# A change to a kernel

A Trainium2 kernel in Tile. Each change is traced through the code before it is run; then its result is given, and at the end why.

## The inputs

From the reference program:

~~~python
D_MODEL = 1024
BATCH = 1
SEQ = 1024
DEPTH = 1
DEC_BATCH = 8
DEC_SEQ = 1
PAST_LEN = 4096
PAGE_SIZE = 128
GDN_HEADS = 8
GDN_DK = 128
GDN_DV = 128
GDN_CONV = 4
GDN_CHUNK = 64
GDN_QK = GDN_HEADS * GDN_DK
GDN_V = GDN_HEADS * GDN_DV
GDN_CONV_CH = 2 * GDN_QK + GDN_V
SWA_Q_HEADS = 16
SWA_KV_HEADS = 4
SWA_GROUP = SWA_Q_HEADS // SWA_KV_HEADS
SWA_HD = 64
SWA_Q = SWA_Q_HEADS * SWA_HD
SWA_KV = SWA_KV_HEADS * SWA_HD
WINDOW = 128
D_FF = 2816
FFN_CONV = 3
IN_WIDTHS = (GDN_CONV_CH, GDN_V, GDN_HEADS, GDN_HEADS, SWA_Q, SWA_KV, SWA_KV, D_MODEL, D_MODEL)
IN_WIDTH = GDN_CONV_CH + GDN_V + 2 * GDN_HEADS + SWA_Q + 2 * SWA_KV + 2 * D_MODEL
EPS = 1e-6
kernel_name = "hybrid_gdn_swa_convffn_adaln_step"
_drawn_inputs = setup_inputs
def setup_inputs(seed: int = 0) -> dict:
    key = jax.random.key(seed)
    ks = jax.random.split(key, 32)
    f32 = jnp.float32
    D = D_MODEL
    def nrm(k, shape, s=1.0):
        return jax.random.normal(k, shape, f32) * s
    dt = jnp.exp(jax.random.uniform(ks[12], (DEPTH, GDN_HEADS), f32, math.log(1e-3), math.log(1e-1)))
    return {
        'x_prompt': nrm(ks[0], (BATCH, SEQ, D)),
        'x_sample': nrm(ks[1], (DEC_BATCH, DEC_SEQ, D)),
        'c_prompt': nrm(ks[2], (BATCH, D)),
        'c_sample': nrm(ks[3], (DEC_BATCH, D)),
        'state_gdn_S': nrm(ks[4], (DEPTH, DEC_BATCH, GDN_HEADS, GDN_DK, GDN_DV), 0.1),
        'state_gdn_conv': nrm(ks[5], (DEPTH, DEC_BATCH, GDN_CONV - 1, GDN_CONV_CH)),
        'cache_swa_k': nrm(ks[6], (DEPTH, DEC_BATCH, WINDOW, SWA_KV_HEADS, SWA_HD)),
        'cache_swa_v': nrm(ks[7], (DEPTH, DEC_BATCH, WINDOW, SWA_KV_HEADS, SWA_HD)),
        'state_ffn_conv': nrm(ks[8], (DEPTH, DEC_BATCH, FFN_CONV - 1, D_FF)),
        'w_mod': nrm(ks[9], (DEPTH, D, 6 * D), 0.5 * D ** -0.5),
        'b_mod': nrm(ks[10], (DEPTH, 6 * D), 0.02),
        'norm1_w': 1.0 + nrm(ks[11], (DEPTH, D), 0.05),
        'norm2_w': 1.0 + nrm(ks[13], (DEPTH, D), 0.05),
        'w_in': nrm(ks[14], (DEPTH, D, IN_WIDTH), D ** -0.5),
        'gdn_conv_w': nrm(ks[15], (DEPTH, GDN_CONV, GDN_CONV_CH), GDN_CONV ** -0.5),
        'gdn_a_log': jnp.log(jax.random.uniform(ks[16], (DEPTH, GDN_HEADS), f32, 1.0, 16.0)),
        'gdn_dt_bias': dt + jnp.log(-jnp.expm1(-dt)),
        'gdn_onorm_w': 1.0 + nrm(ks[17], (DEPTH, GDN_DV), 0.05),
        'w_gdn_out': nrm(ks[18], (DEPTH, GDN_V, D), GDN_V ** -0.5),
        'swa_sinks': nrm(ks[19], (DEPTH, SWA_Q_HEADS)),
        'w_swa_out': nrm(ks[20], (DEPTH, SWA_Q, D), SWA_Q ** -0.5),
        'w_o': nrm(ks[21], (DEPTH, D, D), D ** -0.5),
        'w_ffn_gate': nrm(ks[22], (DEPTH, D, D_FF), D ** -0.5),
        'w_ffn_up': nrm(ks[23], (DEPTH, D, D_FF), D ** -0.5),
        'ffn_conv_w': nrm(ks[24], (DEPTH, FFN_CONV, D_FF), FFN_CONV ** -0.5),
        'ffn_conv_b': nrm(ks[25], (DEPTH, D_FF), 0.02),
        'w_ffn_down': nrm(ks[26], (DEPTH, D_FF, D), D_FF ** -0.5),
        'final_norm_w': 1.0 + nrm(ks[27], (D,), 0.05),
    }
def setup_inputs(seed=0):
    import zlib
    import numpy as np
    out = dict(_drawn_inputs(seed))
    spreads = {}
    factors = {'gdn_onorm_w': 8.0, 'swa_sinks': 8.0, 'ffn_conv_b': 8.0}
    for name, (base, spread) in spreads.items():
        noise = np.random.default_rng([zlib.crc32(name.encode()), seed]).standard_normal(out[name].shape)
        drawn = base * np.exp(spread * noise) if base else spread * noise
        out[name] = __import__('jax').numpy.asarray(drawn.astype(out[name].dtype))
    for name, factor in factors.items():
        out[name] = (out[name] * factor).astype(out[name].dtype)
    return out
~~~

## The kernel

This version passes the check below. Parts that the changes do not touch are left out, as marked.

~~~python
from contextlib import ExitStack
import concourse.bass as bass
import concourse.tile as tile
from concourse import mybir
from concourse.masks import make_identity
from concourse._compat import with_exitstack
F32 = mybir.dt.float32
F32R = mybir.dt.float32r
U32 = mybir.dt.uint32
AF = mybir.ActivationFunctionType
ALU = mybir.AluOpType
AX = mybir.AxisListType
PSUM = bass.MemoryType.PSUM
DRAM = bass.MemoryType.DRAM
P = 128
NP = 1024
NS = 8
NT = NP + NS
KC = 8
H = 8
NCH = 8
FT = 22
CONV_W = 3072
EPS = 1e-6
NEG = -1e30
PARTS = [(0, 384), (384, 384), (768, 264)]
COL_GATE, COL_BETA, COL_SQ = 3072, 4096, 4112
COL_SK, COL_SV, COL_GA, COL_GB = 5136, 5392, 5648, 6672
def bc(ap, dim, n):
    a = ap.unsqueeze(dim)
    shape = list(a.shape)
    shape[dim] = n
    return a.broadcast_to(shape)
class Step:
    def __init__(self, ctx, tc, I, O):
        self.ctx, self.tc, self.nc, self.I, self.O = ctx, tc, tc.nc, I, O
        self.cp = self.pool("cp", 1)
        self.dr = self.pool("dr", 1, DRAM)
        self.b1 = self.pool("b1", 1)
        self.wp = self.pool("wp", 2)
        self.pmm = self.pool("pmm", 3, PSUM)
        self.n, self.bufs = 0, {}
        self.lo_engine = None
        self.filler = iter(())
    def pool(self, name, bufs, space=None, ctx=None):
        kw = {} if space is None else {"space": space}
        return (ctx or self.ctx).enter_context(self.tc.tile_pool(name=name, bufs=bufs, **kw))
    def t(self, pool, shape, tag, dt=F32, bufs=None):
        self.n += 1
        bufs = self.bufs.setdefault((id(pool), tag), bufs)
        kw = {} if bufs is None else {"bufs": bufs}
        return pool.tile(shape, dt, tag=tag, name=f"{tag}_{self.n}", **kw)
    def const(self, shape, name, dt=F32):
        return self.cp.tile(shape, dt, tag=name, name=name)
    def constants(self):
# ... lines 56 to 58 left out
        self.ones = self.const([P, P], "ones")
        nc.gpsimd.memset(self.ones, 1.0)
        self.triu = self.const([P, P], "triu")
        nc.gpsimd.affine_select(out=self.triu, in_=self.ones, pattern=[[1, P]], compare_op=ALU.is_ge,
                                fill=0.0, base=0, channel_multiplier=-1)
        self.tril = self.const([P, P], "tril")
        nc.gpsimd.affine_select(out=self.tril, in_=self.ones, pattern=[[-1, P]], compare_op=ALU.is_ge,
                                fill=0.0, base=0, channel_multiplier=1)
        self.trilu = self.const([P, P], "trilu", U32)
        nc.vector.tensor_copy(self.trilu, self.tril)
        self.stril = self.const([P, P], "stril")
        nc.gpsimd.affine_select(out=self.stril, in_=self.ones, pattern=[[-1, P]], compare_op=ALU.is_gt,
                                fill=0.0, base=0, channel_multiplier=1)
        self.mhalf = self.const([P, 1], "mhalf")
        nc.gpsimd.memset(self.mhalf, -0.5)
        self.phalf = self.const([P, 1], "phalf")
        nc.gpsimd.memset(self.phalf, 0.5)
    def power(self, out, in_, expo):
        e = expo[:in_.shape[0], :]
        self.nc.gpsimd.tensor_tensor(out, in_, e.broadcast_to(list(in_.shape)), op=ALU.pow)
    def split(self, hi, lo, x, eng=None):
        self.nc.scalar.activation(hi, x, AF.Copy)
        (eng or self.nc.vector).tensor_tensor(lo, x, hi.bitcast(F32), op=ALU.subtract)
    def load_w(self, src, width=P, pool=None, bufs=None):
        pool = pool or self.wp
        raw = self.t(pool, [P, KC, width], "wraw", bufs=bufs)
        self.nc.sync.dma_start(raw, src.rearrange("(k p) c -> p k c", p=P))
        hi = self.t(pool, [P, KC, width], "whi", F32R, bufs=bufs and 2)
        lo = self.t(pool, [P, KC, width], "wlo", F32R, bufs=bufs and 2)
        self.split(hi, lo, raw, self.lo_engine)
        return hi, lo
    def win(self, col, width=P):
        return self.load_w(self.I["w_in"][0][:, col:col + width], width)
    def project(self, w, X, evac, parts=(0, 1, 2)):
        whi, wlo = w
        for t in parts:
            n = PARTS[t][1]
            ps = self.t(self.pmm, [P, 512], "mm")[:, :n]
            xh, xl = X[t]
            for k in range(KC):
                self.mm3(ps, whi[:, k, :], wlo[:, k, :], xh[:, k, :], xl[:, k, :], k == 0, k == KC - 1)
            evac(t, ps)
    def mm3(self, ps, whi, wlo, xhi, xlo, first, last):
        mm = self.nc.tensor.matmul
        mm(ps, whi, xhi, start=first, stop=False)
        mm(ps, whi, xlo, start=False, stop=False)
        mm(ps, wlo, xhi, start=False, stop=last)
    def new_parts(self):
        return [(self.t(self.b1, [P, KC, n], f"b1h{t}", F32R), self.t(self.b1, [P, KC, n], f"b1l{t}", F32R))
                for t, (_, n) in enumerate(PARTS)]
    def transpose(self, out, in_):
        p = in_.shape[0]
        self.nc.tensor.transpose(out, in_, self.ident[:p, :p])
    def vectors(self, pool, psum):
        nc, I = self.nc, self.I
# ... lines 114 to 123 left out
        ps = self.t(psum, [P, 512], "tr")
# ... lines 125 to 136 left out
    def conditioning(self, pool, psum):
        nc, I = self.nc, self.I
# ... lines 139 to 145 left out
        ps = self.t(psum, [P, KC, 9], "tr")
# ... lines 147 to 155 left out
        self.mT = self.const([P, 48, 9], "mT")
    def modulation(self, pool, psum, rowtag, tag, lo, wpool=None, bufs=None):
        nc = self.nc
        ps = self.t(psum, [18, 4, P], tag)
        for i in range(4):
            hi, lw = self.load_w(self.I["w_mod"][0][:, (lo + i) * P:(lo + i + 1) * P], pool=wpool, bufs=bufs)
            for k in range(KC):
                nc.tensor.matmul(ps[:, i, :], self.c2[:, 0, k, :], hi[:, k, :], start=k == 0, stop=False)
                nc.tensor.matmul(ps[:, i, :], self.c2[:, 1, k, :], lw[:, k, :], start=False, stop=k == KC - 1)
        rows = self.t(pool, [18, 4, P], rowtag)
        nc.vector.tensor_copy(rows, ps)
        ps = self.t(psum, [P, 4, 18], tag)
        for i in range(4):
            self.transpose(ps[:, i, :], rows[:, i, :])
        m = self.mT[:, lo:lo + 4, :]
        nc.vector.tensor_tensor(m, ps[:, :, 0:9], bc(self.bmod[:, lo:lo + 4], 2, 9), op=ALU.add)
        nc.vector.tensor_tensor(m, m, ps[:, :, 9:18], op=ALU.add)
    def norm_scale(self, name, sc, w):
        a = self.const([P, KC, 9], name)
        self.nc.vector.scalar_tensor_tensor(a, self.mT[:, sc:sc + 8, :], 1.0, bc(w, 2, 9), op0=ALU.add, op1=ALU.mult)
        return a
    def token_norm(self, pool, src, p):
        nc = self.nc
        x = self.t(pool, [P, NP], "x", bufs=4)
        nc.sync.dma_start(x[:p, :], src)
        sq = self.t(pool, [P, NP], "sq", bufs=1)
        ss = self.t(pool, [P, 2], "ss", bufs=3)
        nc.scalar.activation(sq[:p, :], x[:p, :], AF.Square, accum_out=ss[:p, 0:1])
        nc.vector.tensor_scalar(ss[:p, 0:1], ss[:p, 0:1], 1.0 / NP, EPS, op0=ALU.mult, op1=ALU.add)
        self.power(ss[:p, 1:2], ss[:p, 0:1], self.mhalf)
        nc.vector.tensor_scalar_mul(x[:p, :], x[:p, :], ss[:p, 1:2])
        return x
    def norm_part(self, pool, psum, t):
        nc, I = self.nc, self.I
        lo, n = PARTS[t]
# ... lines 191 to 215 left out
        nc, I = self.nc, self.I
        whi, wlo = self.win(COL_BETA, 16)
        ch = self.t(pool, [16, NT], "bach")
        for t, (lo, n) in enumerate(PARTS):
# ... lines 220 to 224 left out
        raw = self.t(psum, [P, 9, 16], "tr")
# ... lines 226 to 261 left out
        ps = self.t(psum, [P, 512], "tr")
# ... lines 263 to 267 left out
        ed = self.t(pool, [P, H, NCH], "ed")
# ... lines 269 to 288 left out
    def attention(self, pool, psum):
        nc, I = self.nc, self.I
# ... lines 291 to 297 left out
        V = self.t(pool, [P, NCH, 256], "V", bufs=1)
        for i in range(2):
            w = self.win(COL_SV + i * P)
            vch = self.t(pool, [P, NT], "vch", bufs=1)
            self.project(w, h, lambda t, ps: nc.scalar.copy(vch[:, PARTS[t][0]:PARTS[t][0] + PARTS[t][1]], ps))
            nc.gpsimd.tensor_copy(vx[:, i, :], vch[:, NP:])
            for c0 in (0, 4):
                tp = self.t(psum, [P, 4, P], "pt")
                for c in range(4):
                    self.transpose(tp[:, c, :], vch[:, (c0 + c) * P:(c0 + c + 1) * P])
                nc.vector.tensor_copy(V[:, c0:c0 + 4, i * P:(i + 1) * P], tp)
        nc.sync.dma_start(self.O[8][0, 0].rearrange("w g d -> w (g d)"), V[:, 7, :])
        for i in range(2):
            self.attention_pair(pool, psum, i, V, sink, kx)
        tp = self.t(psum, [P, 2, P], "pt")
        for i in range(2):
            self.transpose(tp[:, i, :], kx[:, i, 0:P])
        ko = self.t(pool, [P, 256], "ko", bufs=1)
        nc.vector.tensor_copy(ko, tp.rearrange("p a b -> p (a b)"))
        nc.sync.dma_start(self.O[6][0, 0].rearrange("w g d -> w (g d)"), ko)
        self.sample_attention(pool, psum, sink, kx, vx)
    def attention_pair(self, pool, psum, i, V, sink, kx):
        nc = self.nc
        h = self.h
        KH = [self.t(pool, [P, NP], "kh", F32R, bufs=2) for _ in range(2)]
        KL = [self.t(pool, [P, NP], "kl", F32R, bufs=2) for _ in range(2)]
        def k_out(t, ps):
            lo, n = PARTS[t]
            np_ = min(n, NP - lo)
            for s in range(2):
                a, b = slice(s * 64, s * 64 + 64), slice(64 - s * 64, 128 - s * 64)
                src = ps[a, :np_]
                hi = KH[s][a, lo:lo + np_]
                nc.scalar.activation(hi, src, AF.Copy)
                nc.scalar.activation(KH[s][b, lo:lo + np_], src, AF.Copy)
                nc.vector.tensor_tensor(KL[s][a, lo:lo + np_], src, hi.bitcast(F32), op=ALU.subtract)
                nc.vector.tensor_tensor(KL[s][b, lo:lo + np_], src, hi.bitcast(F32), op=ALU.subtract)
            if t == 2:
                nc.vector.tensor_copy(kx[:, i, :], ps[:, P:P + 136])
        self.project(self.win(COL_SK + i * P), h, k_out)
        for s in range(2):
            g = 2 * i + s
            Q = []
            for j in range(2):
                qt = 2 * g + j
                Qp = [self.t(pool, [P, NP], "qst", F32R, bufs=4) for _ in range(2)]
                Q += Qp
                def q_out(t, ps, Qp=Qp, qt=qt):
                    lo, n = PARTS[t]
                    np_ = min(n, NP - lo)
                    for r in range(2):
                        a, b = slice(r * 64, r * 64 + 64), slice(64 - r * 64, 128 - r * 64)
                        hi = Qp[r][a, lo:lo + np_]
                        nc.scalar.activation(hi, ps[a, :np_], AF.Copy, scale=0.125)
                        nc.vector.scalar_tensor_tensor(Qp[r][b, lo:lo + np_], ps[a, :np_], 0.125, hi.bitcast(F32),
                                                       op0=ALU.mult, op1=ALU.subtract)
                    if t == 2:
                        nc.vector.tensor_scalar_mul(self.qs[:, qt, :], ps[:, 256:264], 0.125)
                self.project(self.win(COL_SQ + qt * P), h, q_out)
            ob = [self.t(pool, [P, NP], "obt", bufs=3) for _ in range(2)]
            for n in range(NCH):
                self.attention_block(pool, psum, g, n, Q, KH[s], KL[s], V, sink[:, 4 * g:4 * g + 4], ob)
                if n % 2:
                    self.fill()
            for j in range(2):
                nc.sync.dma_start(self.ob[2 * g + j][:, 0:NP], ob[j])
    def attention_block(self, pool, psum, g, n, Q, KH, KL, V, sink, ob):
        nc = self.nc
        E = self.t(pool, [P, 4, P], "E", bufs=3)
        lo = max(0, n - 1) * P
# ... lines 368 to 413 left out
        nc, I = self.nc, self.I
# ... lines 415 to 452 left out
        ps = self.t(psum, [P, P], "ot")
# ... lines 454 to 466 left out
        nc.scalar.activation(pr, ps, AF.Exp, bias=sk[:, 3:4], accum_out=sk[:, 4:5])
# ... lines 468 to 470 left out
        ps = self.t(psum, [P, P], "ot")
# ... lines 472 to 484 left out
    def delta_setup(self):
        nc = self.nc
        self.oa = self.t(self.dr, [8, P, NT], "oa")
        self.zl = self.const([P, 24, 11], "zl")
        self.sgs = self.const([P, H, NS], "sgs")
        self.unit = self.const([P, 8, 32], "unit")
        nc.gpsimd.memset(self.unit, 0.0)
        for g in range(4):
            nc.gpsimd.affine_select(out=self.unit[32 * g:32 * g + 32], in_=self.unit[32 * g:32 * g + 32],
                                    pattern=[[1, 8], [-1, 32]], compare_op=ALU.not_equal, fill=1.0,
                                    base=8 * g, channel_multiplier=0)
# ... lines 496 to 513 left out
    def delta_project(self, pa, pool, h):
        nc = self.nc
        K = self.t(pool, [P, NCH, P], "K", bufs=2)
        Q = self.t(pool, [P, NCH, P], "Q", bufs=2)
        V = self.t(pool, [P, NCH, P], "v0", bufs=1)
        self.conv_tile(pa, 8 + h, K)
        self.conv_tile(pa, h, Q)
        self.conv_tile(pa, 16 + h, V)
        sg = self.t(pool, [P, NT], "sg", bufs=2)
        def gate_out(t, ps):
            lo, n = PARTS[t]
            th = self.t(pa, [P, 512], "th", bufs=2)[:, :n]
            nc.scalar.activation(th, ps, AF.Tanh, scale=0.5)
            nc.vector.scalar_tensor_tensor(sg[:, lo:lo + n], th, 1.0, ps, op0=ALU.add, op1=ALU.mult)
        self.project(self.win(COL_GATE + h * P), self.h, gate_out)
        nc.gpsimd.tensor_copy(self.sgs[:, h, :], sg[:, NP:NT])
        return K, Q, V, sg
    def delta_prepare(self, pool, psum, h, K, Q, V):
        nc = self.nc
        G = self.t(pool, [P, NCH, P], "G", bufs=1)
        rows = self.drow[h * NCH:(h + 1) * NCH]
        nc.sync.dma_start(G, rows[:, 0, :].unsqueeze(0).broadcast_to([P, NCH, P]))
        nc.gpsimd.affine_select(out=G, in_=G, pattern=[[0, NCH], [1, P]], compare_op=ALU.is_ge, fill=NEG,
                                base=0, channel_multiplier=-1)
        nc.vector.tensor_tensor(G, G, bc(self.d[:, h, :], 2, P), op=ALU.subtract)
        nc.scalar.activation(G, G, AF.Exp)
        kd = self.t(pool, [P, NCH, P], "kd", bufs=2)
        n2 = self.t(pool, [P, 2, NCH], "n2", bufs=2)
        for a, src in ((0, K), (1, Q)):
            for c0 in (0, 4):
                tp = self.t(psum, [P, 4, P], "tp", bufs=2)
                for c in range(4):
                    self.transpose(tp[:, c, :], src[:, c0 + c, :])
                junk = self.t(pool, [P, P], "osq", bufs=1)
                for c in range(4):
                    nc.scalar.activation(junk, tp[:, c, :], AF.Square, accum_out=n2[:, a, c0 + c:c0 + c + 1])
                if a == 0:
                    nc.vector.tensor_tensor(kd[:, c0:c0 + 4, :], tp, bc(self.edd[:, h, c0:c0 + 4], 2, P), op=ALU.mult)
        nc.vector.tensor_scalar_add(n2, n2, 4 * EPS)
        nk = self.t(pool, [P, NCH], "nk", bufs=2)
        self.power(nk, n2[:, 0, :], self.phalf)
        nc.vector.tensor_scalar_mul(nk, nk, 0.5)
        c1 = self.t(pool, [P, 2, NCH], "c1", bufs=2)
        nc.vector.reciprocal(c1[:, 1, :], n2[:, 0, :])
        nc.vector.tensor_tensor(c1[:, 0, :], c1[:, 1, :], self.beta[:, h, 0:8], op=ALU.mult)
        nc.vector.tensor_scalar_mul(c1[:, 1, :], c1[:, 0, :], -1.0)
        A = self.t(pool, [P, NCH, P], "A", bufs=2)
        U = G
        for c0 in range(0, NCH, 2):
            kk = self.t(psum, [P, 2, 2, P], "tp", bufs=2)
            for c in range(2):
                nc.tensor.matmul(kk[:, 0, c, :], K[:, c0 + c, :], K[:, c0 + c, :], start=True, stop=True)
                nc.tensor.matmul(kk[:, 1, c, :], K[:, c0 + c, :], Q[:, c0 + c, :], start=True, stop=True)
            nc.vector.tensor_tensor(A[:, c0:c0 + 2, :], kk[:, 1], G[:, c0:c0 + 2, :], op=ALU.mult)
            for c in range(2):
                nc.vector.scalar_tensor_tensor(U[:, c0 + c, :], kk[:, 0, c, :], c1[:, 1, c0 + c:c0 + c + 1],
                                               G[:, c0 + c, :], op0=ALU.mult, op1=ALU.mult)
        vn = self.t(pool, [P, NCH, P], "vn", bufs=2)
        for c0 in (0, 4):
            tp = self.t(psum, [P, 4, P], "tp", bufs=2)
            for c in range(4):
                self.transpose(tp[:, c, :], V[:, c0 + c, :])
            nc.vector.tensor_tensor(vn[:, c0:c0 + 4, :], tp, bc(nk[:, c0:c0 + 4], 2, P), op=ALU.mult)
        for c in (0, 4):
            e = self.t(pool, [P, 4, P], "ed", bufs=1)
            nc.sync.dma_start(e, rows[c:c + 4, 1, :].unsqueeze(0).broadcast_to([P, 4, P]))
            nc.vector.tensor_tensor(Q[:, c:c + 4, :], Q[:, c:c + 4, :], e, op=ALU.mult)
        W = self.unit_inverse(pool, psum, U, self.W[h % 2])
        return Q, kd, A, vn, W, n2, c1
    def delta_scan(self, pool, psum, h, K, sg, Qd, kd, A, vn, W, n2, c1):
        nc = self.nc
        S = None
        so = self.t(pool, [P, NCH], "so", bufs=2)
        f = self.t(pool, [P, NCH], "f", bufs=2)
        for n in range(NCH):
            if n % 4 == 0:
                ops = self.t(psum, [P, 4, P], "o", bufs=1)
            if S is None:
                y = vn[:, n, :]
            else:
                y = self.t(pool, [P, P], "y", bufs=2)
                ks = self.t(psum, [P, P], "rc", bufs=2)
                nc.tensor.matmul(ks, K[:, n, :], S, start=True, stop=True)
                nc.vector.scalar_tensor_tensor(y, ks, self.ned[:, h, n:n + 1], vn[:, n, :], op0=ALU.mult, op1=ALU.add)
            sp = self.t(psum, [P, P], "rc", bufs=2)
            nc.tensor.matmul(sp, W[:, n, :], y, start=True, stop=True)
            s = self.t(pool, [P, P], "s", bufs=2)
            nc.scalar.activation(s, sp, AF.Copy, scale=c1[:, 0, n:n + 1])
            ds = self.t(psum, [P, P], "rc", bufs=2)
            nc.tensor.matmul(ds, kd[:, n, :], s, start=True, stop=True)
            o = ops[:, n % 4, :]
            if S is not None:
                nc.tensor.matmul(o, Qd[:, n, :], S, start=True, stop=False)
            nc.tensor.matmul(o, A[:, n, :], s, start=S is None, stop=True)
            S2 = self.t(pool, [P, P], "S", bufs=2)
            if S is None:
                nc.vector.tensor_copy(S2, ds)
            else:
                nc.vector.scalar_tensor_tensor(S2, S, self.edl[:, h, n:n + 1], ds, op0=ALU.mult, op1=ALU.add)
            S = S2
            if n % 4 == 3:
                c0 = n - 3
                junk = self.t(pool, [P, P], "osq2", bufs=1)
                for c in range(4):
                    nc.scalar.activation(junk, ops[:, c, :], AF.Square, accum_out=so[:, c0 + c:c0 + c + 1])
                nc.vector.tensor_scalar_mul(so[:, c0:c0 + 4], so[:, c0:c0 + 4], 1.0 / P)
                nc.vector.scalar_tensor_tensor(so[:, c0:c0 + 4], n2[:, 1, c0:c0 + 4], EPS * P, so[:, c0:c0 + 4],
                                               op0=ALU.mult, op1=ALU.add)
                self.power(f[:, c0:c0 + 4], so[:, c0:c0 + 4], self.mhalf)
                on = vn[:, c0:c0 + 4, :]
                nc.vector.tensor_tensor(on, ops, bc(f[:, c0:c0 + 4], 2, P), op=ALU.mult)
                tp = self.t(psum, [P, 4, P], "rc", bufs=2)
                for c in range(4):
                    self.transpose(tp[:, c, :], on[:, c, :])
                g = sg[:, c0 * P:(c0 + 4) * P]
                nc.vector.scalar_tensor_tensor(g, tp.rearrange("p c i -> p (c i)"), self.onw, g,
                                               op0=ALU.mult, op1=ALU.mult)
        nc.sync.dma_start(self.O[2][0, 0, h], S)
        nc.sync.dma_start(self.oa[h][:, 0:NP], sg[:, 0:NP])
    def unit_inverse(self, pool, psum, U, W):
        nc = self.nc
        ud = self.t(self.dr, [NCH, 4, 32, 32], "ud", bufs=2)
        for b in range(4):
            r = slice(32 * b, 32 * b + 32)
            nc.sync.dma_start(ud[:, b].rearrange("n j i -> j n i"), U[r, :, r])
        pairs = [(slice(a, a + 32), slice(a + 32, a + 64)) for a in (0, 64)]
        U32 = self.t(pool, [P, NCH, 32], "U32", bufs=1)
        UZ = self.t(pool, [P, NCH, 64], "UZ", bufs=1)
        U64, Zb = UZ[0:64], UZ[64:128]
        for a, b in pairs:
            nc.gpsimd.tensor_copy(U32[a], U[a, :, b])
        nc.gpsimd.tensor_copy(U64, U[0:64, :, 64:128])
        MR = self.t(pool, [P, 32, 32], "MR", bufs=1)
        for g in range(4):
            nc.sync.dma_start(MR[32 * g:32 * g + 32], ud.rearrange("n b j i -> (n b) j i"))
        nc.vector.memset(MR.rearrange("p j i -> p (j i)")[:, ::33], 1.0)
        T = self.t(pool, [P, 8, 32], "T", bufs=1)
        nc.gpsimd.tensor_copy(T, self.unit)
        for i in range(1, 32):
            tmp = self.t(pool, [P, 8, 32], "tmp", bufs=1)
            m = tmp[:, :, 0:i + 1]
            nc.vector.tensor_tensor(m, T[:, :, 0:i + 1], bc(MR[:, 0:i + 1, i], 1, 8), op=ALU.mult)
            nc.vector.tensor_reduce(T[:, :, i], m, axis=AX.X, op=ALU.add)
        wd = self.t(self.dr, [NCH, 4, 32, 32], "wd", bufs=2)
        for g in range(4):
            nc.sync.dma_start(wd[:, :, 8 * g:8 * g + 8, :].rearrange("n b q i -> (n b) q i"), T[32 * g:32 * g + 32])
        W32 = self.t(pool, [P, NCH, 32], "W32", bufs=1)
        for b in range(4):
            nc.sync.dma_start(W32[32 * b:32 * b + 32], wd[:, b].rearrange("n q i -> q n i"))
        TT = self.t(pool, [P, 2, NCH, 32], "TT", bufs=1)
        nc.gpsimd.memset(TT[0:32, 1], 0.0)
        flat = lambda a: a.rearrange("p n i -> p (n i)")
        nc.vector.transpose(flat(TT[:, 0]), flat(W32))
        nc.vector.transpose(flat(TT[32:64, 1]), flat(W32[32:64]))
        for b in range(4):
            r = slice(32 * b, 32 * b + 32)
            nc.scalar.copy(W[r, :, r], W32[r])
        zp = self.t(psum, [P, NCH, 32], "tp", bufs=2)
        Zc = self.t(pool, [P, NCH, 32], "Zc", bufs=1)
        qp = self.t(psum, [P, NCH, 32], "tp", bufs=2)
        for n in range(NCH):
            for a, b in pairs:
                nc.tensor.matmul(zp[b, n, :], U32[a, n, :], TT[a, 0, n, :], start=True, stop=True)
        for a, b in pairs:
            nc.scalar.copy(Zc[b], zp[b])
        for n in range(NCH):
            for a, b in pairs:
                nc.tensor.matmul(qp[a, n, :], Zc[b, n, :], W32[b, n, :], start=True, stop=True)
        w01 = self.t(pool, [32, NCH, 32], "w01", bufs=1)
        nc.scalar.copy(w01, qp[0:32])
        for a, b in pairs:
            nc.scalar.copy(W[a, :, b], qp[a])
        nc.vector.transpose(flat(TT[32:64, 0]), flat(w01))
        zp = self.t(psum, [P, NCH, 2, 32], "tp", bufs=2)
        for n in range(NCH):
            nc.tensor.matmul(zp[64:128, n], U64[:, n, :], TT[0:64, :, n, :], start=True, stop=True)
        nc.scalar.copy(Zb, zp[64:128].rearrange("p n a i -> p n (a i)"))
        qp = self.t(psum, [64, NCH, 64], "tp", bufs=2)
# ... lines 692 to 695 left out
    def sample_delta(self, pa, pool, psum):
        nc, I = self.nc, self.I
        zl, cw = self.zl, self.cw
        room = [self.t(pool, [P, NP], "v0"), self.t(pool, [P, NP], "G")]
        used = [0, 0]
        def small(r, *shape):
            n = 1
            for x in shape:
                n *= x
            v = room[r][:, used[r]:used[r] + n]
            used[r] += n
            letters = "abcd"[:len(shape)]
            return v.rearrange(f"p ({' '.join(letters)}) -> p {' '.join(letters)}", **dict(zip(letters, shape)))
        st = small(0, 24, NS, 3)
        act, tmp = small(0, 24, NS), small(0, 24, NS)
        nc.sync.dma_start(self.O[5][0][:, 0:2, :], I["state_gdn_conv"][0][:, 1:3, :])
        for c0 in range(0, 24, 8):
            rows = self.t(pool, [24, NP], "MR")
            nc.sync.dma_start(rows, I["state_gdn_conv"][0].rearrange("b j c -> (b j) c")[:, c0 * P:(c0 + 8) * P])
            tp = self.t(psum, [P, 8, 24], "tp")
# ... lines 716 to 719 left out
        for j in range(3):
            nc.vector.tensor_tensor(tmp, st[:, :, :, j], bc(cw[:, j, :], 2, NS), op=ALU.mult)
            nc.vector.tensor_tensor(act, act, tmp, op=ALU.add)
        nc.scalar.activation(tmp, act, AF.Tanh, scale=0.5)
        nc.vector.scalar_tensor_tensor(act, tmp, 1.0, act, op0=ALU.add, op1=ALU.mult)
        for c0 in range(0, 24, 4):
            tp = self.t(psum, [11, 4, P], "tp")
            for c in range(4):
                self.transpose(tp[:, c, :], zl[:, c0 + c, :])
            zr = self.t(pool, [11, 4 * P], "TT")
            nc.scalar.copy(zr, tp.rearrange("r c i -> r (c i)"))
            nc.sync.dma_start(self.O[4][0, 0][:, c0 * P:(c0 + 4) * P], zr[0:3, :])
            nc.sync.dma_start(self.O[5][0][:, 2, c0 * P:(c0 + 4) * P], zr[3:11, :])
        flat = lambda a: a.rearrange("p a h b -> p (a h b)")
        f3 = lambda a: a.rearrange("p h b -> p (h b)")
        qk = act[:, 0:16, :].rearrange("p (a h) b -> p a h b", a=2)
        v = act[:, 16:24, :]
        sq = small(1, 2, H, NS)
        nc.vector.tensor_tensor(sq, qk, qk, op=ALU.mult)
        ps = self.t(psum, [P, 1], "rc")
# ... lines 740 to 767 left out
        ps = self.t(psum, [H * NS, P], "rc")
# ... lines 769 to 773 left out
        ps = self.t(psum, [H * NS, 1], "rc")
# ... lines 775 to 779 left out
        for h in range(H):
# ... lines 781 to 783 left out
            nc.sync.dma_start(db, dlr[h].unsqueeze(0).broadcast_to([P, NS, P]))
            nc.gpsimd.tensor_tensor(db, db, bc(kq[:, h, :, 0], 2, P), op=ALU.mult)
            for b in range(NS):
                nc.vector.scalar_tensor_tensor(S0[:, b, :], S0[:, b, :], self.egb[:, b, 0, h:h + 1], db[:, b, :],
                                               op0=ALU.mult, op1=ALU.add)
            nc.sync.dma_start(self.O[3][0][:, h].rearrange("b k v -> k b v"), S0)
    def rows_rsqrt(self, pool, psum, ps, n, scale, eps):
        nc = self.nc
        r = self.t(pool, [P, 2], "rrs", bufs=2)
        nc.vector.tensor_scalar(r[:n, 0:1], ps, scale, eps, op0=ALU.mult, op1=ALU.add)
        self.power(r[:n, 1:2], r[:n, 0:1], self.mhalf)
        dg = self.t(pool, [P, P], "osq")
        nc.vector.tensor_scalar_mul(dg[:n, :n], self.ident[:n, :n], r[:n, 1:2])
        out = self.t(psum, [P, n], "rc")
        nc.tensor.matmul(out, self.ones[:n, :], dg[:n, :n], start=True, stop=True)
        return out
    def load_parts(self, pool, src):
        out = []
        for t, (lo, n) in enumerate(PARTS):
            hi = self.t(pool, [P, KC, n], f"b2h{t}", F32R, bufs=1)
            lw = self.t(pool, [P, KC, n], f"b2l{t}", F32R, bufs=1)
            for k in range(KC):
                r = self.t(pool, [P, 384], "b2r", bufs=3)[:, :n]
                self.nc.sync.dma_start(r, src[k, :, lo:lo + n])
                self.split(hi[:, k, :], lw[:, k, :], r)
            out.append((hi, lw))
        return out
    def sigmoid(self, out, ps, th):
        self.nc.scalar.activation(th, ps, AF.Tanh, scale=0.5)
        self.nc.vector.tensor_scalar(out, th, 0.5, 0.5, op0=ALU.mult, op1=ALU.add)
    def fill(self, n=1):
        self.later(lambda: [next(self.filler, None) for _ in range(n)])
    def later(self, f, by=1000000):
        p = self.tc.cur_priority
        self.tc.cur_priority = p + by
        r = f()
        self.tc.cur_priority -= by
        return r
    def gates(self, pool):
        nc = self.nc
        self.sgb, self.sga = self.t(self.dr, [8, P, NT], "sgb"), self.t(self.dr, [8, P, NT], "sga")
        for col, dst in ((COL_GB, self.sgb), (COL_GA, self.sga)):
            for j in range(8):
                w = self.win(col + j * P)
                def out(t, ps):
                    lo, n = PARTS[t]
                    s = self.t(pool, [P, 384], "gt", bufs=2)[:, :n]
                    nc.scalar.activation(s, ps, AF.Tanh, scale=0.5)
                    nc.gpsimd.tensor_scalar(s, s, 0.5, 0.5, op0=ALU.mult, op1=ALU.add)
                    nc.sync.dma_start(dst[j][:, lo:lo + n], s)
                for t in range(3):
                    self.project(w, self.h, out, parts=(t,))
                    yield
    def branches(self, pool, pool2):
        nc, I = self.nc, self.I
        ub = [self.t(pool, [P, KC, n], f"t{t}", bufs=1) for t, (_, n) in enumerate(PARTS)]
        ob = self.load_parts(pool2, self.ob)
        for j in range(8):
            sb = self.t(pool, [P, NT], "sgx", bufs=1)
            nc.sync.dma_start(sb, self.sgb[j])
            def yb_out(t, ps):
                lo, n = PARTS[t]
                nc.vector.tensor_tensor(ub[t][:, j, :], ps, sb[:, lo:lo + n], op=ALU.mult)
            self.project(self.load_w(I["w_swa_out"][0][:, j * P:(j + 1) * P]), ob, yb_out)
        oa = self.load_parts(pool2, self.oa)
        self.mix = self.new_parts()
        for j in range(8):
            sa = self.t(pool, [P, NT], "sgx", bufs=1)
            nc.sync.dma_start(sa, self.sga[j])
            def ya_out(t, ps):
                lo, n = PARTS[t]
                u, v = ub[t][:, j, :], sa[:, lo:lo + n]
                nc.vector.tensor_tensor(v, ps, v, op=ALU.mult)
                nc.vector.tensor_tensor(u, u, v, op=ALU.add)
                self.split(self.mix[t][0][:, j, :], self.mix[t][1][:, j, :], u)
            self.project(self.load_w(I["w_gdn_out"][0][:, j * P:(j + 1) * P]), oa, ya_out)
    def residual(self, xpool, pool, psum):
        nc, I = self.nc, self.I
        mT, mT2 = self.mT, self.a2
        self.x1 = [self.t(xpool, [P, KC, n], f"x1_{t}", bufs=1) for t, (_, n) in enumerate(PARTS)]
        for t, (lo, n) in enumerate(PARTS):
            for c in range(0, n, P):
                w = min(P, n - c)
                x = self.t(pool, [P, NP], "xr", bufs=2)
                src = I["x_prompt"][0][lo + c:lo + c + P, :] if w == P else I["x_sample"].rearrange("b s d -> (b s) d")
                nc.sync.dma_start(x[:w, :], src)
                for k0 in (0, 4):
                    ps = self.t(psum, [P, 4, P], "xt", bufs=2)
                    for k in range(4):
                        self.transpose(ps[:, k, :w], x[:w, (k0 + k) * P:(k0 + k + 1) * P])
                    nc.scalar.copy(self.x1[t][:, k0:k0 + 4, c:c + w], ps[:, :, :w])
        wo = []
        w_o = lambda j: I["w_o"][0][:, j * P:(j + 1) * P]
        for j in range(6):
            raw = self.t(self.wp, [P, KC, P], "wraw")
            nc.sync.dma_start(raw, w_o(j).rearrange("(k p) c -> p k c", p=P))
            hi = self.t(pool, [P, KC, P], f"woh{j}", F32R, bufs=1)
            lw = self.t(pool, [P, KC, P], f"wol{j}", F32R, bufs=1)
            self.split(hi, lw, raw)
            wo.append((hi, lw))
        self.h2 = []
        for t, (lo, n) in enumerate(PARTS):
            for j in range(8):
                w = wo[j] if j < 6 else self.load_w(w_o(j))
                self.project(w, self.mix, lambda t, ps: self.add_gated(t, ps, j, 16), parts=(t,))
            self.h2.append(self.second_norm(pool, psum, t, n))
    def add_gated(self, t, ps, j, m):
        nc = self.nc
        n = PARTS[t][1]
        np_ = n // P * P
        x = self.x1[t][:, j, :]
        nc.vector.scalar_tensor_tensor(x[:, :np_], ps[:, :np_], self.mT[:, m + j, 8:9], x[:, :np_],
                                       op0=ALU.mult, op1=ALU.add)
        if n % P:
            tmp = self.t(self.cp, [P, NS], "gtmp", bufs=2)
            nc.vector.tensor_tensor(tmp, ps[:, np_:n], self.mT[:, m + j, 0:8], op=ALU.mult)
            nc.vector.tensor_tensor(x[:, np_:n], x[:, np_:n], tmp, op=ALU.add)
    def second_norm(self, pool, psum, t, n):
        nc = self.nc
# ... lines 903 to 922 left out
        hl = self.t(self.b1, [P, KC, n], f"b1l{t}", F32R)
# ... lines 924 to 935 left out
        nc, I = self.nc, self.I
# ... lines 937 to 947 left out
        tmp = self.t(pool, [P, FT, NS], "ftmp", bufs=1)
        nc.vector.tensor_tensor(sp, st[:, :, :, 0], bc(fcw[:, 0, :], 2, NS), op=ALU.mult)
        nc.vector.tensor_tensor(tmp, st[:, :, :, 1], bc(fcw[:, 1, :], 2, NS), op=ALU.mult)
        nc.vector.tensor_tensor(sp, sp, tmp, op=ALU.add)
# ... lines 952 to 955 left out
        for f0 in range(0, FT, group):
# ... lines 957 to 970 left out
    def ffn_tile(self, pool, f, sp):
        nc, I = self.nc, self.I
# ... lines 973 to 979 left out
        col = lambda j: fcw[:, j, f:f + 1]
        nc.vector.tensor_scalar(a[:, :NP], z[:, 2:2 + NP], col(2), col(3), op0=ALU.mult, op1=ALU.add)
        nc.vector.scalar_tensor_tensor(a[:, :NP], z[:, 0:NP], col(0), a[:, :NP], op0=ALU.mult, op1=ALU.add)
        nc.vector.scalar_tensor_tensor(a[:, :NP], z[:, 1:1 + NP], col(1), a[:, :NP], op0=ALU.mult, op1=ALU.add)
        nc.vector.scalar_tensor_tensor(a[:, NP:], z[:, 2 + NP:], col(2), sp[:, f, :], op0=ALU.mult, op1=ALU.add)
        th = self.t(pool, [P, NT], "fth", bufs=1)
        nc.scalar.activation(th, a, AF.Tanh, scale=0.5)
        nc.vector.scalar_tensor_tensor(a, th, 1.0, a, op0=ALU.add, op1=ALU.mult)
        hi = self.t(pool, [P, NT], "fhi", F32R, bufs=3)
        lo = self.t(pool, [P, NT], "flo", F32R, bufs=3)
        def up(t, ps):
            c, n = PARTS[t]
            s = slice(c, c + n)
            nc.vector.scalar_tensor_tensor(a[:, s], ps, 0.5, a[:, s], op0=ALU.mult, op1=ALU.mult)
            self.split(hi[:, s], lo[:, s], a[:, s])
        self.project(self.load_w(I["w_ffn_up"][0][:, f * P:(f + 1) * P]), self.h2, up)
        return hi, lo
    def ffn_down(self, pool, f0, acts, last=False):
        nc, I = self.nc, self.I
        ws = []
        for i in range(len(acts)):
            raw = self.t(self.wp, [P, NP], "wraw")
            nc.sync.dma_start(raw, I["w_ffn_down"][0][(f0 + i) * P:(f0 + i + 1) * P, :])
            hi = self.t(pool, [P, NP], "wdh", F32R, bufs=2)
            lo = self.t(pool, [P, NP], "wdl", F32R, bufs=2)
            self.split(hi, lo, raw)
            ws.append((hi, lo))
        order = [(j, t) for t in range(3) for j in range(8)] if last else [(j, t) for j in range(8) for t in range(3)]
        for j, t in order:
            c, n = PARTS[t]
            ps = self.t(self.pmm, [P, 512], "mm")[:, :n]
            for i, ((wh, wl), (ah, al)) in enumerate(zip(ws, acts)):
                self.mm3(ps, wh[:, j * P:(j + 1) * P], wl[:, j * P:(j + 1) * P], ah[:, c:c + n], al[:, c:c + n],
                         i == 0, i == len(acts) - 1)
            self.add_gated(t, ps, j, 40)
    def last_norm(self, pool, psum):
        nc, I = self.nc, self.I
        fw = self.t(pool, [P, NP], "fw", bufs=1)
        nc.sync.dma_start(fw, I["final_norm_w"].unsqueeze(0).broadcast_to([P, NP]))
        for t, (lo, n) in enumerate(PARTS):
# ... lines 1020 to 1040 left out
    def run(self):
# ... lines 1042 to 1058 left out
        with S() as ca:
            pg, pa = self.pool("pg", 1, ctx=ca), self.pool("pa", 1, ctx=ca)
            self.filler = self.gates(pg)
            with S() as c:
                pool, psum = self.pool("p2", 1, ctx=c), self.pool("q2", 1, PSUM, ctx=c)
                self.attention(pool, psum)
            with S() as c:
                pool, psum = self.pool("p4", 1, ctx=c), self.pool("q4", 1, PSUM, ctx=c)
                self.W = [self.t(pool, [P, NCH, P], f"W{i}", bufs=1) for i in range(2)]
                for w in self.W:
                    nc.gpsimd.memset(w, 0.0)
                K, Q, V, sg = self.delta_project(pa, pool, 0)
                for h in range(H):
                    r = self.delta_prepare(pool, psum, h, K, Q, V)
                    nxt = self.later(lambda: self.delta_project(pa, pool, h + 1), 5000) if h + 1 < H else None
                    self.fill(3)
                    self.later(lambda: self.modulation(pg, self.pmm, "mrow", "mm", 16 + 4 * h))
                    self.delta_scan(pool, psum, h, K, sg, *r)
                    if nxt:
                        K, Q, V, sg = nxt
                self.sample_delta(pa, pool, psum)
                self.fill(100)
                self.a2 = self.norm_scale("a2", 32, self.n2w)
        with S() as c:
            pool, pool2 = self.pool("p6", 1, ctx=c), self.pool("p6b", 1, ctx=c)
            self.branches(pool, pool2)
        with S() as c:
            xpool = self.pool("px", 1, ctx=c)
            with S() as c2:
                pool, psum = self.pool("p7", 1, ctx=c2), self.pool("q7", 1, PSUM, ctx=c2)
                self.residual(xpool, pool, psum)
            with S() as c2:
                pool, psum = self.pool("p8", 1, ctx=c2), self.pool("q8", 1, PSUM, ctx=c2)
                self.feed_forward(pool, psum)
            with S() as c2:
                pool, psum = self.pool("p9", 1, ctx=c2), self.pool("q9", 1, PSUM, ctx=c2)
                self.last_norm(pool, psum)
@with_exitstack
def body(ctx, tc, I, O):
    Step(ctx, tc, I, O).run()
_INS = ['x_prompt', 'x_sample', 'c_prompt', 'c_sample', 'state_gdn_S', 'state_gdn_conv', 'cache_swa_k',
# ... lines 1100 to 1102 left out
_OUTS = [((1, 1024, 1024), 'float32'), ((8, 1, 1024), 'float32'),
# ... lines 1104 to 1108 left out
def kernel(**inputs):
# ... lines 1110 to 1116 left out
    for name in _INS:
        a = _np.ascontiguousarray(inputs[name])
        arrays[f"in_{name}_dram"] = a
        ins[name] = nc.dram_tensor(f"in_{name}_dram", a.shape, _mybir.dt.from_np(a.dtype), kind="ExternalInput").ap()
    for i, (shape, dtype) in enumerate(_OUTS):
        dt = _mybir.dt.from_np(_np.dtype(dtype))
        outs.append(nc.dram_tensor(f"out_{i}_dram", shape, dt, kind="ExternalOutput").ap())
# ... lines 1124 to 1128 left out
~~~

## The check

Each version is built for the chip and then run in the instruction-level simulator with its race detector on. The run must end, and the outputs must be finite and agree with the reference within bounds. A version can fail by a data race, a semaphore race, a deadlock, NaN or inf, wrong values, a read of memory that it has not written, or a refusal by the build. The simulator fills memory that was never written with NaN and refuses most reads of bytes that still belong to an earlier tile. Tile gives a tile its slot at its first write; tiles of one tag take their slots in the order in which the code first writes them, while other ready work may be reordered; a deadlock over slots is found when the kernel is built.

## Change 1, to the kernel above

~~~diff
--- before.py
+++ after.py
@@ -79,16 +79,16 @@
     def split(self, hi, lo, x, eng=None):
         self.nc.scalar.activation(hi, x, AF.Copy)
         (eng or self.nc.vector).tensor_tensor(lo, x, hi.bitcast(F32), op=ALU.subtract)
-    def load_w(self, src, width=P, pool=None, bufs=None):
-        pool = pool or self.wp
-        raw = self.t(pool, [P, KC, width], "wraw", bufs=bufs)
-        self.nc.sync.dma_start(raw, src.rearrange("(k p) c -> p k c", p=P))
-        hi = self.t(pool, [P, KC, width], "whi", F32R, bufs=bufs and 2)
-        lo = self.t(pool, [P, KC, width], "wlo", F32R, bufs=bufs and 2)
+    def load_split(self, pool, shape, src, tag, bufs=None):
+        hi, lo = (self.t(pool, shape, tag + x, F32R, bufs=bufs) for x in "hl")
+        raw = lo.bitcast(F32)
+        self.nc.sync.dma_start(raw, src)
         self.split(hi, lo, raw, self.lo_engine)
         return hi, lo
-    def win(self, col, width=P):
-        return self.load_w(self.I["w_in"][0][:, col:col + width], width)
+    def load_w(self, src, width=P, pool=None, bufs=None):
+        return self.load_split(pool or self.wp, [P, KC, width], src.rearrange("(k p) c -> p k c", p=P), "w", bufs)
+    def win(self, col, width=P, pool=None, bufs=None):
+        return self.load_w(self.I["w_in"][0][:, col:col + width], width, pool, bufs)
     def project(self, w, X, evac, parts=(0, 1, 2)):
         whi, wlo = w
         for t in parts:
@@ -802,10 +802,11 @@
         for t, (lo, n) in enumerate(PARTS):
             hi = self.t(pool, [P, KC, n], f"b2h{t}", F32R, bufs=1)
             lw = self.t(pool, [P, KC, n], f"b2l{t}", F32R, bufs=1)
-            for k in range(KC):
-                r = self.t(pool, [P, 384], "b2r", bufs=3)[:, :n]
-                self.nc.sync.dma_start(r, src[k, :, lo:lo + n])
-                self.split(hi[:, k, :], lw[:, k, :], r)
+            for k0 in (0, 4):
+                k = slice(k0, k0 + 4)
+                raw = lw[:, k].bitcast(F32)
+                self.nc.sync.dma_start(raw, src[k, :, lo:lo + n].rearrange("k p n -> p k n"))
+                self.split(hi[:, k], lw[:, k], raw)
             out.append((hi, lw))
         return out
     def sigmoid(self, out, ps, th):
@@ -824,7 +825,7 @@
         self.sgb, self.sga = self.t(self.dr, [8, P, NT], "sgb"), self.t(self.dr, [8, P, NT], "sga")
         for col, dst in ((COL_GB, self.sgb), (COL_GA, self.sga)):
             for j in range(8):
-                w = self.win(col + j * P)
+                w = self.win(col + j * P, pool=pool, bufs=1)
                 def out(t, ps):
                     lo, n = PARTS[t]
                     s = self.t(pool, [P, 384], "gt", bufs=2)[:, :n]
@@ -875,12 +876,7 @@
         wo = []
         w_o = lambda j: I["w_o"][0][:, j * P:(j + 1) * P]
         for j in range(6):
-            raw = self.t(self.wp, [P, KC, P], "wraw")
-            nc.sync.dma_start(raw, w_o(j).rearrange("(k p) c -> p k c", p=P))
-            hi = self.t(pool, [P, KC, P], f"woh{j}", F32R, bufs=1)
-            lw = self.t(pool, [P, KC, P], f"wol{j}", F32R, bufs=1)
-            self.split(hi, lw, raw)
-            wo.append((hi, lw))
+            wo.append(self.load_split(pool, [P, KC, P], w_o(j).rearrange("(k p) c -> p k c", p=P), f"wo{j}", 1))
         self.h2 = []
         for t, (lo, n) in enumerate(PARTS):
             for j in range(8):
@@ -998,12 +994,7 @@
         nc, I = self.nc, self.I
         ws = []
         for i in range(len(acts)):
-            raw = self.t(self.wp, [P, NP], "wraw")
-            nc.sync.dma_start(raw, I["w_ffn_down"][0][(f0 + i) * P:(f0 + i + 1) * P, :])
-            hi = self.t(pool, [P, NP], "wdh", F32R, bufs=2)
-            lo = self.t(pool, [P, NP], "wdl", F32R, bufs=2)
-            self.split(hi, lo, raw)
-            ws.append((hi, lo))
+            ws.append(self.load_split(pool, [P, NP], I["w_ffn_down"][0][(f0 + i) * P:(f0 + i + 1) * P, :], "wd", 2))
         order = [(j, t) for t in range(3) for j in range(8)] if last else [(j, t) for j in range(8) for t in range(3)]
         for j, t in order:
             c, n = PARTS[t]
@@ -1072,7 +1063,7 @@
                     r = self.delta_prepare(pool, psum, h, K, Q, V)
                     nxt = self.later(lambda: self.delta_project(pa, pool, h + 1), 5000) if h + 1 < H else None
                     self.fill(3)
-                    self.later(lambda: self.modulation(pg, self.pmm, "mrow", "mm", 16 + 4 * h))
+                    self.later(lambda: self.modulation(pg, self.pmm, "mrow", "mm", 16 + 4 * h, pg, 1))
                     self.delta_scan(pool, psum, h, K, sg, *r)
                     if nxt:
                         K, Q, V, sg = nxt
~~~

### Trace

1. Hunks in order.
 - `load_w` becomes `load_split`. The `wraw`/`whi`/`wlo` tags go; `wh`/`wl` arrive. The DMA lands in `lo.bitcast(F32)` and the split runs in place.
 - `win` gains `pool` and `bufs`.
 - `load_parts`: tag `b2r` goes. Two DMAs of four k rows go straight into `lw`, each followed by one split.
 - `gates`: weights come from `pool` (which is `pg`) with `bufs=1`, no longer from `wp` with two slots.
 - `residual`: six `wo` pairs through `load_split`, tags `wo{j}h`/`wo{j}l`, one slot each.
 - `ffn_down`: tags `wdh`/`wdl`, two slots, no raw tile.
 - `run`: `modulation(..., 16 + 4 * h, pg, 1)`, so its weights also come from `pg`, one slot.

2. In-place split. Question: does `lo = x - hi` with `x` in `lo`'s own bytes spoil anything? `split` first does `nc.scalar.activation(hi, x, AF.Copy)`, which reads the raw words, then `tensor_tensor(lo, x, hi.bitcast(F32), op=ALU.subtract)`. The subtract both reads and overwrites the raw words, after `hi` is written, because it reads `hi`. Output and first input coincide element for element, with no shift. The Vector page's overlap warning is about partial overlap in the two-port modes, and `tensor_tensor` has no two-port mode. The values are those of the old code. The DMA moves F32 to an F32 view, so there is no cast to force the software queue. For the values, closed by the order of the two lines in `split`.

3. First writers of new names. `wl` is first written by the DMA through its bitcast view, and `wh` by the Copy activation. Both cover the full tile [128, 8, width] before any matmul reads `whi[:, k, :]` or `wlo[:, k, :]`. No unwritten byte remains there.

4. `load_parts`. For `k0 = 0`, `src[0:4, :, lo:lo+n]` is [4, 128, n], rearranged to [128, 4, n]; the destination `lw[:, 0:4]` is [128, 4, n]. For `k0 = 4` rows 4 to 7 go the same way. With n = 264 in the last part the shapes agree. Partitions come from dim 0 of the SBUF side and the rearrangement is on the DRAM side, as the DMA rules want. Nothing found.

5. `gates` with one slot. Question: is a weight still live when other code wants the same tag? The generator does `w = self.win(col + j * P, pool=pool, bufs=1)` and then `for t in range(3): self.project(...); yield`. After the first `yield` of a j, two projections that read `w` have not been traced yet. They are traced only by later `fill` calls. So `w` cannot be released until code after the suspension point has run.

6. Where the generator stands when `modulation` is traced. In `attention_pair` the printed line `if n % 2: self.fill()` runs 4 times per s, with s = 0, 1 and i = 0, 1: 16 steps. Three steps make one j. Steps 1–3 are j = 0, steps 13–15 are j = 4, and step 16 loads j = 5 and projects t = 0. In `run`, h = 0 does `fill(3)`: j = 5 t = 1, j = 5 t = 2, then j = 6 is loaded and projected for t = 0. The generator suspends with j = 6's `wh` and `wl` live. `fill(3)` keeps the remainder, so at every h in 0..7 one projection of a new j is done and two remain: after h the count is 19 + 3h, never a multiple of three. At h = 7 it is 40, and `fill(100)` finishes the rest of 48. Parts of `attention`, `attention_block` and `sample_attention` are left out; the count uses the printed fills.

7. The modulation right after. `modulation(pg, self.pmm, "mrow", "mm", 16 + 4 * h, pg, 1)` calls `load_w(..., pool=wpool, bufs=bufs)` with `wpool = pg`. The tags are again `wh` and `wl` of `pg`. `self.bufs.setdefault((id(pool), tag), bufs)` already holds 1 from `gates`. So the first modulation weight needs the only `wl` slot, held by j = 6. Its DMA into `raw` is the first write of that new tile and must wait for j = 6's release, that is for the t = 1 and t = 2 projections of j = 6.

8. Could those projections go first, since other ready work may be reordered? They are traced at h = 1's `fill(3)`, after `modulation`. Each takes `self.t(self.pmm, [P, 512], "mm")`. `modulation` takes its own `ps = self.t(psum, [18, 4, P], tag)` with `psum = self.pmm` and `tag = "mm"`. Tiles of one tag are first written in code order, so modulation's `mm` tile must be first written before j = 6's t = 1 `mm` tile.
 - Its first write is the matmul on `hi[:, k, :]`, the weight for i = 0.
 - That weight needs the `pg` slot.
 - The slot needs j = 6's t = 1 and t = 2 matmuls.
 - Those need `mm` tiles that come behind modulation's.
 The ring closes. Three `mm` slots do not help, because the order, not the number, blocks. `later` raises `cur_priority`, which alters preference among ready work and not this order.

9. Was the same shape harmless before? Formerly j = 6's weight lay in one of two `wp` slots of `whi` and `wlo`, with the raw words in their own tag. The other slot stayed free to rotate for modulation's four loads and for `delta_project`. That second slot was what kept the ring open, and `pg` with `bufs=1` has none.

10. Remaining places. In `residual`, each `wo{j}` tag is used once per call, so one slot serves. In `ffn_down` the `wdh`/`wdl` tags keep two slots; the group size is in left-out lines, but the old tags already had two with all of `ws` live. In space, `pg` gains two tiles of 4 KiB per partition while `wp` loses two `wraw` slots of 4 KiB, an even exchange there. Callers of `load_w` in left-out lines may pass a `bufs`; their totals cannot be formed.

11. Weighing. The values of the in-place split and the shapes of the reshaped DMAs hold. The one fault met is the slot cycle in `pg` at h = 0, fixed by code order on every schedule, and detected when the kernel is built. The residual doubt is a hidden `fill` that would shift the remainder. The forecast is a deadlock over the `wh`/`wl` slots of `pg`.

Verdict before the run: it deadlocks (chance of passing: 6 in 100).

### Result

The version deadlocked.

~~~text
DeadlockException: Deadlock detected!
Tile z_987_6456 (needed by I-6457, InstMemset from kernel.py::499) is waiting for a slot of tag 'z' of pool 'pa' (bufs=2); all of that tag's slots are held by z_971_6264, z_979_6360.
Tile wl_989_6459 (needed by I-6460, InstDMACopy from kernel.py::85) is waiting for a slot of tag 'wl' of pool 'wp' (bufs=2); all of that tag's slots are held by wl_973_6267, wl_981_6363.
Tile wl_837_5724 (needed by I-5725, InstDMACopy from kernel.py::85) is waiting for a slot of tag 'wl' of pool 'pg' (bufs=1); all of that tag's slots are held by wl_832_5689.
Tile ed_1099_7080 (needed by I-7081, InstDMACopy from kernel.py::579) is waiting for a slot of tag 'ed' of pool 'p4' (bufs=1); all of that tag's slots are held by ed_1098_7077.
Tile G_1254_7985 (needed by I-7986, InstDMACopy from kernel.py::535) is waiting for a slot of tag 'G' of pool 'p4' (bufs=1); all of that tag's slots are held by G_1077_6972.
Tile T_1281_8112 (needed by I-8113, InstTensorCopy from kernel.py::651) is waiting for a slot of tag 'T' of pool 'p4' (bufs=1); all of that tag's slots are held by T_1104_7099.
Tile TT_1315_8217 (needed by I-8218, InstMemset from kernel.py::664) is waiting for a slot of tag 'TT' of pool 'p4' (bufs=1); all of that tag's slots are held by TT_1138_7204.
If the tiles on a line above must be live at the same time, raise bufs= for their tag or give some of them another tag.
  line 1115, in kernel: with _tile.TileContext(nc) as tc:
~~~

## Why change 1 failed

Another version passed the same check. Against the failing version (the hunks that bear on the fault; 5 others are left out):

~~~diff
--- before.py
+++ after.py
@@ -38,7 +38,8 @@
         self.dr = self.pool("dr", 1, DRAM)
         self.b1 = self.pool("b1", 1)
         self.wp = self.pool("wp", 2)
-        self.pmm = self.pool("pmm", 3, PSUM)
+        self.pmm = self.pool("pmm", 2, PSUM)
+        self.pmf = self.pool("pmf", 1, PSUM)
         self.n, self.bufs = 0, {}
         self.lo_engine = None
         self.filler = iter(())
@@ -309,6 +310,7 @@
         nc.sync.dma_start(self.O[8][0, 0].rearrange("w g d -> w (g d)"), V[:, 7, :])
         for i in range(2):
             self.attention_pair(pool, psum, i, V, sink, kx)
+        self.fill(2)
         tp = self.t(psum, [P, 2, P], "pt")
         for i in range(2):
             self.transpose(tp[:, i, :], kx[:, i, 0:P])
@@ -833,7 +834,7 @@
                     nc.gpsimd.tensor_scalar(s, s, 0.5, 0.5, op0=ALU.mult, op1=ALU.add)
                     nc.sync.dma_start(dst[j][:, lo:lo + n], s)
                 for t in range(3):
-                    self.project(w, self.h, out, parts=(t,))
+                    self.project(w, self.h, out, (t,), self.pmf)
                     yield
     def branches(self, pool, pool2):
         nc, I = self.nc, self.I
@@ -1063,7 +1064,7 @@
                     r = self.delta_prepare(pool, psum, h, K, Q, V)
                     nxt = self.later(lambda: self.delta_project(pa, pool, h + 1), 5000) if h + 1 < H else None
                     self.fill(3)
-                    self.later(lambda: self.modulation(pg, self.pmm, "mrow", "mm", 16 + 4 * h, pg, 1))
+                    self.later(lambda: self.modulation(pg, self.pmf, "raw", "mm", 16 + 4 * h, pg, 1))
                     self.delta_scan(pool, psum, h, K, sg, *r)
                     if nxt:
                         K, Q, V, sg = nxt
~~~

`gates` loads `w = self.win(col + j * P, pool=pool, bufs=1)` and yields after each of three projections. The printed fills make 16 steps, then `self.fill(3)` at h = 0 makes 19, so j = 6 is suspended after one projection, its weights live. `self.modulation(pg, self.pmm, ..., pg, 1)` then asks for the same one-slot `wl` tag.

The name counter matches: `wl_832`, one `mm`, one `gt`, modulation's `mm`, its `wh`, then `wl_837`, the tile said to wait for `wl_832`. Modulation's `mm` tile is first written by a matmul on that weight. The later projections that would free `wl_832` need `mm` tiles of the same tag, which come behind it. The ring closes; the deciding rule is the check's first-write order for a tag, with the slot line from the message. The `z`, `wp`, `ed`, `G`, `T` and `TT` lines are likely knock-on.

The repair's `self.fill(2)` brings 16 to 18, six whole weights. Each later `fill(3)` then runs one whole j before modulation, so this cures the ring. The `pmf` pool only takes filler and modulation out of the main `mm` order; alone it would keep the ring, since both still share one tag there (not run). In the first kernel two slots of `whi` and `wlo` protected these lines.

On a chip. The build stops while the instructions are being ordered, so no program exists and nothing reaches a chip.

The trace in hindsight. The forecast was right, and the cause is the one reported. Steps 5 to 8 decided it: j = 6 live after one projection, then modulation's i = 0 weight asking for `pg`'s only slot. Recounted: 16 + 3 = 19, 19 + 3h reaches 40 at h = 7, and 48 steps in all; these agree.



The doubt about a hidden `fill` in left-out lines is settled as far as h = 0: the five-name gap from `wl_832` to `wl_837` fits exactly one projection between the two loads, where two would give seven. Step 10's group size in `ffn_down` stays open, resting on left-out lines.

To carry over. When a suspended generator and other code are moved to one single-slot weight tag while sharing a PSUM tag, count the generator's steps at each interleaving point and check that no weight is live there with its remaining uses still untraced.
